# A change to a kernel

A Trainium2 kernel in raw Bass. Each change is traced through the code before it is run; then its result is given, and at the end why.

## The inputs

From the reference program:

~~~python
D_MODEL = 1024
BATCH = 1
SEQ = 256
DEPTH = 2
GRID_W = 64
CTX_LEN = 256
N_MIXERS = 3
NORM_EPS = 1e-6
CHUNK = 64
GLA_HEADS = 4
GLA_KEY = D_MODEL // 2
GLA_VAL = D_MODEL
GLA_DK = GLA_KEY // GLA_HEADS
GLA_DV = GLA_VAL // GLA_HEADS
GLA_RANK = 16
GLA_GATE_NORM = 16.0
GLA_IN = 2 * GLA_KEY + 2 * GLA_VAL + 2 * GLA_RANK
RW_HEAD = 64
RW_HEADS = D_MODEL // RW_HEAD
RW_DECAY_LORA = 64
RW_A_LORA = 64
RW_G_LORA = 160
RW_GN_EPS = 64e-5
MB_INNER = 2 * D_MODEL
MB_HEADDIM = 64
MB_HEADS = MB_INNER // MB_HEADDIM
MB_GROUPS = 4
MB_HPG = MB_HEADS // MB_GROUPS
MB_STATE = 128
MB_BC = MB_GROUPS * MB_STATE
MB_CONV_W = 5
MB_CONV_CH = MB_INNER + 2 * MB_BC
MB_IN = 2 * MB_INNER + 2 * MB_BC + 2 * MB_HEADS
D_FF = 2816
N_EXPERTS = 8
TOP_K = 2
D_FF_EXPERT = 3584
N_GLA = len(range(0, DEPTH, N_MIXERS))
N_RWKV = len(range(1, DEPTH, N_MIXERS))
N_MAMBA = len(range(2, DEPTH, N_MIXERS))
N_DENSE = len(range(0, DEPTH, 2))
N_MOE = len(range(1, DEPTH, 2))
~~~

The reference program's inputs, by name, type and shape:

~~~text
x: float32 [1, 256, 1024]
c: float32 [1, 1024]
ctx: float32 [1, 256, 1024]
c_ctx: float32 [1024]
mod_w: float32 [2, 1024, 6144]
mod_b: float32 [2, 6144]
norm_g: float32 [2, 4, 1024]
gla_w_in: float32 [1, 1024, 3104]
gla_w_g2: float32 [1, 2, 16, 512]
gla_b_g: float32 [1, 2, 512]
gla_norm_g: float32 [1, 256]
gla_w_out: float32 [1, 1024, 1024]
rw_mu: float32 [1, 6, 1024]
rw_w_rkv: float32 [1, 3, 1024, 1024]
rw_w_o: float32 [1, 1024, 1024]
rw_w0: float32 [1, 2, 1024]
rw_w1: float32 [1, 2, 1024, 64]
rw_w2: float32 [1, 2, 64, 1024]
rw_a0: float32 [1, 2, 1024]
rw_a1: float32 [1, 2, 1024, 64]
rw_a2: float32 [1, 2, 64, 1024]
rw_g1: float32 [1, 1024, 160]
rw_g2: float32 [1, 160, 1024]
rw_k_k: float32 [1, 1024]
rw_k_a: float32 [1, 1024]
rw_r_k: float32 [1, 16, 64]
rw_ln_g: float32 [1, 1024]
rw_ln_b: float32 [1, 1024]
mb_w_in: float32 [0, 1024, 5184]
mb_conv_w: float32 [0, 5, 3072]
mb_conv_b: float32 [0, 3072]
mb_dt_bias: float32 [0, 2, 32]
mb_a_log: float32 [0, 2, 32]
mb_d: float32 [0, 32]
mb_norm_g: float32 [0, 2048]
mb_w_out: float32 [0, 2048, 1024]
ff_w_gu: float32 [1, 1024, 5632]
ff_w_d: float32 [1, 2816, 1024]
moe_router: float32 [1, 1024, 8]
moe_w_gu: float32 [1, 8, 1024, 7168]
moe_w_d: float32 [1, 8, 3584, 1024]
~~~

## The kernel

This version passes the check below. Parts that the changes do not touch are left out, as marked.

~~~python
import concourse.bass as bass
from concourse import mybir
from contextlib import ExitStack
import numpy as np
F32 = mybir.dt.float32
ALU = mybir.AluOpType
ACT = mybir.ActivationFunctionType
AX = mybir.AxisListType
P = 128
D = 1024
KT = D // P
SEG = 256
TOK = 2 * SEG
CH = 64
# ... lines 15 to 32 left out
SC = SEG // CH
GW = 64
GRK = 160
DECAY = float(np.exp(-0.5))
# ... lines 37 to 42 left out
GCOLS = 896
# ... lines 44 to 48 left out
def hybrid_backbone(nc, A, out):
    ctx = ExitStack()
    with ctx:
# ... lines 52 to 57 left out
        ring_arena = sb("ring_arena", RING * SLOT + ARENA)
# ... lines 59 to 113 left out
        KK, KEY = at(0, SC, HP, CH), at(2048, SC, HP, CH)
        AA = [at(4096 + 2048 * d, SC, HP, CH) for d in range(2)]
        SG = [at(8192 + 2048 * d, SC, HP, CH) for d in range(2)]
# ... lines 117 to 124 left out
        WL, AL = at(24576, SEG), at(24832, SEG)
        LW1, LA1, LG1 = at(25088, KT, P), at(26112, KT, P), at(27136, KT, GRK)
        LW2, LA2 = at(28416, D), at(29440, D)
# ... lines 128 to 142 left out
        WORK = []
# ... lines 144 to 162 left out
        PG = at(11984, 2, CAP)
        PW = at(12208, 2, CAP)
        PWT = at(12432, SEG)
        YA = at(12688, 2, D)
        GAIN_ROW, GAIN_DIAG = sq[:, :], at(15600, KT, P)
        X_TM = X[:, :, 0:SEG].rearrange("p (t k) c -> p t k c", t=2)
        SS, MEAN_SQ, FIN_STD, FIN_RSTD = at(15552, 2, 2), at(15560, 2), at(15568, 2), at(15576, 2)
        RT = at(14736, KT, NE)
        LOG, SEL, EXL, RK0 = (at(14800 + 16 * n, 2, NE) for n in range(4))
        CMB, RK = (at(14864 + 16 * PARTS * n, 2, PARTS * NE) for n in range(2))
        GT, EQ = at(14960, 2, NE, NE), at(15088, 2, NE, NE)
        TRI = at(15216, NE, NE)
        SLOTS = at(15280, P)
        BEFORE = at(15408, P)
        MX = at(15536, 2)
        OT = at(15600, 2, D)
        OVER, BELOW, COUNT = (masks2[:, 16 * n:16 * n + MORE_PARTS] for n in range(3))
        EXPERT = masks2[:, 48:48 + MORE_PARTS].bitcast(mybir.dt.int32)
        more_i = masks2[:, 64:64 + 2 * MORE_ITEMS + 1].bitcast(mybir.dt.int32)
        MORE_ON, MORE_PART = masks2[:, 96:96 + MORE_ITEMS], masks2[:, 112:112 + MORE_ITEMS]
        PICK = masks2[:, 128:128 + MORE_ITEMS * MORE_PARTS].rearrange("p (a b) -> p a b", a=MORE_ITEMS)
        gu_slots = [ring_arena[:, GU_SLOT * i:GU_SLOT * i + GU_SLOT] for i in range(GU_RING)]
        wd_slots = [arena[:, 17664 + WD_SLOT * i:17664 + WD_SLOT * i + WD_SLOT] for i in range(WD_RING)]
        S = {n: sem(n) for n in (
            "x_in vec_in small_in consts zeroed "
            "ff_mm x_t x_t_out vec_t vec_out csil csil_zero mod_mm mod_copy mod_sel mod_add mod_out "
            "sq_ready sq_used std_ready nt_ready h_ready post_done "
# ... lines 190 to 196 stand in the diff
        def mod(layer, j, k, sg):
            c = 96 * layer + 2 * (8 * j + k) + (1 - sg)
            return mods[:, c:c + 1]
        def pre_gain(layer, sub, k, sg):
            c = (layer * 4 + 2 * sub) * 16 + 2 * k + (1 - sg)
            return gain[:, c:c + 1]
        def post_gain(layer, sub, k, sg):
            c = (layer * 4 + 2 * sub + 1) * 16 + 2 * k + (1 - sg)
            return gain[:, c:c + 1]
        def second_items(eng, item):
            eng.wait_ge(S["route"], 1)
            with eng.Fori(0, MORE_ITEMS) as x:
                over = eng.value_load(more_i[0:1, bass.ds(x, 1)], min_val=0, max_val=1)
                with eng.If(over > 0):
                    item(eng.value_load(more_i[0:1, bass.ds(x + MORE_ITEMS, 1)], min_val=0, max_val=MORE_PARTS - 1), x + NE)
            return eng.value_load(more_i[0:1, 2 * MORE_ITEMS:2 * MORE_ITEMS + 1], min_val=NE, max_val=NE + MORE_ITEMS)
        def two_banks(b):
            return banks[:, 512 * b:512 * b + 1024].rearrange("p (a b) -> p a b", a=HP)
        def scan_banks(d, half):
            return two_banks(4 * d + 2 * half)
        def pick(v, d, g):
            return v[:, g % SC if d == 0 else SC - 1 - g % SC, :, :]
        def flat4(v):
            return v[:, :, :, :].rearrange("p c a b -> p (c a b)")
        def by_chunk(bank):
            return bank[:, 0:SEG].rearrange("p (c t) -> p c t", c=SC)
        def tok_cols(sg):
            return slice(SEG * sg, SEG * sg + SEG)
        pe_s = [sem(f"scan_pe{d}") for d in range(2)]
        dv_s = [sem(f"scan_dve{d}") for d in range(2)]
# ... lines 227 to 241 left out
        def stream(name, views, said, start, step):
            first[name] = len(chunks)
            for i, v in enumerate(views):
                chunks.append(v)
                frees.append((S[said], start + step * (i + 1)))
        def mod_rounds(layer, r):
            w = A["mod_w"][layer]
            return [w[k * P:(k + 1) * P, 2048 * r:2048 * r + 2048].rearrange("(o p) n -> p o n", o=1) for k in range(KT)]
        stream("mod0", mod_rounds(0, 0), "mod_mm", 0, 1)
        w_in_gla = A["gla_w_in"][0]
# ... lines 252 to 258 left out
        stream("gla_o", cols256(A["gla_w_out"][0], 4), "pj", 41, 2)
        stream("mod3", mod_rounds(1, 0), "mod_mm", 24, 1)
        ffa, ffb = cols256(A["ff_w_gu"][0][:, 0:DFF], 11), cols256(A["ff_w_gu"][0][:, DFF:2 * DFF], 11)
# ... lines 262 to 264 left out
        ffd_views = [A["ff_w_d"][0].rearrange("(k p) n -> p k n", p=P)[:, 2 * i:2 * i + 2, :] for i in range(11)]
# ... lines 266 to 271 left out
        rkv = A["rw_w_rkv"][0]
# ... lines 273 to 276 left out
        for sg in range(2):
            for n, name in ((1, "k"), (2, "v")):
                stream(f"rw_{name}{sg}", cols256(rkv[n], 4), "pj", PJ1[sg] + 34 + 8 * "kv".index(name), 2)
        for i in range(4):
            stream(f"rw_r{i}", cols256(rkv[0], 4)[i:i + 1], "pj", PJ1[1] + 50 + 2 * i, 2)
            stream(f"mod5_{i}", mod_rounds(1, 2)[2 * i:2 * i + 2], "mod_mm", 40 + 2 * i, 1)
        stream("rw_o", cols256(A["rw_w_o"][0], 4), "pj", PROJ_END[1], 2)
        PE_STEPS, DV_STEPS, AC_STEPS, FR_STEPS = [], [], [], []
        for lat in range(2):
            PE_STEPS.append(["PK"] + ["Mrb"] * lat + ["LakV", "W"] + ["Mrk"] * lat + ["SA"] + ["y0", "y"] * lat + ["U"])
            DV_STEPS.append(["Lak"] + ["Mrb", "Mrk", "y"] * lat + ["U", "ST"])
            AC_STEPS.append(["Kt", "W", "SA"])
            FR_STEPS.append(["A0", "A"] + ["R"] * lat)
        LV_STEPS = [[f"L{l}" for l in range(6)]] * 2
        ZV_STEPS = [["Z0a", "Z0b"] + [f"{x}{l}" for l in range(5) for x in "St"] + ["S5a", "S5b"]] * 2
        ZA_STEPS = [[f"C{l}" for l in range(6)]] * 2
        class Steps:
            def __init__(self, steps, sems):
                self.steps, self.sems = steps, sems
            def value(self, lat, i, name):
                n = len(self.steps[lat])
                return SC * len(self.steps[0]) * lat + i * n + self.steps[lat].index(name) + 1
            def before(self, lat, i):
                return SC * len(self.steps[0]) * lat + i * len(self.steps[lat])
        PES, DVS, ACS, FRS = Steps(PE_STEPS, pe_s), Steps(DV_STEPS, dv_s), Steps(AC_STEPS, ac_s), Steps(FR_STEPS, fr_s)
        LVS, ZVS, ZAS = Steps(LV_STEPS, lv_s), Steps(ZV_STEPS, zv_s), Steps(ZA_STEPS, za_s)
        all_scanned = SC * (len(PE_STEPS[0]) + len(PE_STEPS[1]))
        def slot(cid, k):
            v = ring[:, (cid % RING) * SLOT:(cid % RING + 1) * SLOT]
            return v.rearrange("p (k n) -> p k n", k=k)
# ... lines 307 to 312 stand in the diff
                sp.dma_start(x_tm[:, 2 * n:2 * n + 2, :],
                             A[name][0].rearrange("(t p) d -> p t d", p=P)).then_inc(S["x_in"], 16)
            for n, pack in enumerate(PACKS):
                row = 0
                for name, rows in pack:
                    v = A[name]
                    while len(v.shape) > 2:
                        v = v.rearrange("a b ... -> (a b) ...")
                    if len(v.shape) == 2:
                        v = v.rearrange("a b -> (a b)")
                    sp.dma_start(packs[row:row + rows, n, :], v.rearrange("(r c) -> r c", c=P)).then_inc(S["vec_in"], 16)
                    row += rows
            for cid, src in enumerate(chunks):
                if cid >= RING:
                    sp.wait_ge(*frees[cid - RING])
                for lat, name in enumerate(("rw_k1", "rw_o")):
# ... lines 329 to 334 stand in the diff
                if cid == RING - 1:
                    sp.wait_ge(S["vec_out"], 3)
                    sp.wait_ge(S["x_t_out"], KT)
                    sp.wait_ge(S["zeroed"], 1)
                    for d in range(2):
                        sp.dma_start(W2[16 * d:16 * d + 16, d, :], A["gla_w_g2"][0, d]).then_inc(S["small_in"], 16)
            gu, wd = A["moe_w_gu"][0], A["moe_w_d"][0]
            def expert(e, n):
                for g in range(GROUPS):
                    for half in range(2):
                        col = half * FE + GCOLS * g
                        for kp in range(4):
                            u = 8 * g + 4 * half + kp
                            src = gu[e, 256 * kp:256 * kp + 256, col:col + GCOLS].rearrange("(k p) n -> p k n", p=P)
                            sp.wait_ge(S["gu_used"], GU_UNITS * n + u + 1)
                            sp.dma_start(gu_slots[u % GU_RING].rearrange("p (k n) -> p k n", k=2), src).then_inc(gu_in[u % GU_RING], 16)
                for u in range(WD_UNITS):
                    src = wd[e, SEG * u:SEG * u + SEG, :].rearrange("(k p) n -> p k n", p=P)
                    sp.wait_ge(S["wd_used"], WD_UNITS * n + u + 1)
                    sp.dma_start(wd_slots[u % WD_RING].rearrange("p (k n) -> p k n", k=2), src).then_inc(wd_in[u % WD_RING], 16)
            with sp.Fori(0, NE) as e:
                expert(e, e)
            def more(x, n):
                e = sp.value_load(EXPERT[0:1, bass.ds(x, 1)], min_val=0, max_val=NE - 1)
                expert(e, n)
            second_items(sp, more)
            for q in range(4):
                t, h = q // 2, q % 2
                sp.wait_ge(S["out_c"], q + 1)
                sp.dma_start(out[0, P * t:P * t + P, 512 * h:512 * h + 512],
                             OT[:, t, 512 * h:512 * h + 512]).then_inc(S["stored"], 16)
            sp.wait_ge(S["stored"], 64)
        @block.gpsimd
        def _(pool):
# ... lines 369 to 395 left out
            pool.wait_ge(S["post_done"], KT)
            for q in range(2):
                rows = slice(CH * q, CH * q + CH)
                def select(v, op, base, mult, pattern):
                    g.affine_select(out=v[rows], in_=v[rows], compare_op=op, fill=0.0, base=base,
                                    pattern=pattern, channel_multiplier=mult).then_inc(S["masks1"], 1)
                    count[0] += 1
                    pool.wait_ge(S["masks1"], count[0])
                if q == 0:
                    count = [0]
                    for v in [x for m in LM for x in m]:
                        link(g.memset(v, -1.0))
                    for v in STRICT + INCL + [EYE2]:
                        link(g.memset(v, 1.0))
                    link(g.memset(HEAD_ONES[:, :], 0.0))
                    link(g.memset(HEAD_ONES[0:CH, 0:CH], 1.0))
                    link(g.memset(HEAD_ONES[CH:P, CH:P], 1.0))
                select(STRICT[0], ALU.is_gt, 0, -1, [[1, CH]])
                select(STRICT[1], ALU.is_gt, 0, 1, [[-1, CH]])
                select(INCL[0], ALU.is_ge, 0, -1, [[1, CH]])
                select(INCL[1], ALU.is_ge, 0, 1, [[-1, CH]])
                select(EYE2, ALU.is_equal, 0, 1, [[-1, CH]])
                for m in range(6):
                    h, b, nb = 2 ** m, 2 ** (m + 1), CH // 2 ** (m + 1)
                    for w in range(2):
                        cols = LM[m][w].rearrange("p (n z) -> p n z", z=b)
                        link(g.memset(cols[rows, :, (0 if w == 0 else h):(h if w == 0 else b)], 0.0))
                        lo = h if w == 1 else 0
# ... lines 424 to 440 stand in the diff
            pool.dma_start(GW2A[:, :], A["rw_g2"][0, 0:P, :]).then_inc(S["rw_small"], 16)
            pool.dma_start(GW2B[0:GRK - P, :], A["rw_g2"][0, P:GRK, :]).then_inc(S["rw_small"], 16)
            pool.wait_ge(S["post_done"], 4 * KT)
            pool.dma_start(RT[:, :, :], A["moe_router"][0].rearrange("(k p) n -> p k n", p=P)).then_inc(S["rt_in"], 16)
            link(g.memset(TRI[:, :, :], 1.0))
            link(g.memset(BEFORE[:, :], 1.0))
            link(g.memset(YA[:, :, :], 0.0))
            link(g.memset(PWT[0:CAP, :], 0.0))
            g.affine_select(out=TRI[:, :, :], in_=TRI[:, :, :], compare_op=ALU.is_gt, fill=0.0, base=0,
                            pattern=[[1, NE], [-1, NE]], channel_multiplier=0).then_inc(S["consts"], 1)
            g.affine_select(out=BEFORE[:, :], in_=BEFORE[:, :], compare_op=ALU.is_gt, fill=0.0, base=0,
                            pattern=[[1, P]], channel_multiplier=-1).then_inc(S["consts"], 1)
            g.iota(SLOTS[:, :], pattern=[[1, P]], base=0, channel_multiplier=0, allow_small_or_imprecise_dtypes=True).then_inc(S["consts"], 1)
            pool.wait_ge(S["o_in"], HP)
            pool.wait_ge(S["b_mm"], HP)
            g.iota(EXPERT, pattern=[[0, PARTS - 1], [1, NE]], base=0, channel_multiplier=0).then_inc(S["consts"], 1)
        @block.tensor
        def _(pe):
            T = nc.tensor
            def stat(n, k, width, bank=7):
                pe.wait_ge(S["sq_ready"], KT * n + k + 1)
                T.matmul(ps[bank][:, 0:width], ones[:, :], sq[:, (k % 2) * TOK:(k % 2) * TOK + width],
                         start=(k == 0), stop=(k == KT - 1)).then_inc(S["sq_used"], 1)
            def norm_stats(n, width):
                for k in range(KT):
                    stat(n, k, width)
            pe.wait_ge(S["consts"], 6)
# ... lines 468 to 512 left out
            def project(cid, src, width, n_chunks, between=None, first_k=None):
                for i in range(n_chunks):
                    arrived(pe, cid + i)
                    w = slot(cid + i, KT)
                    for j in range(2):
# ... lines 518 to 520 left out
                        for k in range(KT):
                            if first_k and i + j == 0:
                                first_k(k)
                            ins = T.matmul(b[:, 0:width], w[:, k, j * P:j * P + P], src[:, k, :],
# ... lines 525 to 660 left out
                        for k in range(2):
                            ins = T.matmul(ps[4 * half + j // 2][:, cols], w[:, k, j * P:j * P + P],
                                           HID[:, 2 * i + k, tok_cols(half)], start=(i == 0 and k == 0 and j % 2 == 0),
                                           stop=(i == last and k == 1), skip_group_check=True)
                        if i == last and j % 2 == 1:
                            ins.then_inc(S["ffo"], 1)
                        if i < last and j == KT - 1:
                            ins.then_inc(S["ffd"], 1)
                        if half and i in (1, 3):
                            stat(3 + i // 2, j, SEG, 0)
                        if half and i == last and j >= 3:
                            stat(5, j - 3, SEG, 0)
                    if half and 2 <= i < last:
                        mod_step(4, i - 2, ps[1])
            for k in range(5, KT):
                stat(5, k, SEG, 0)
            pe.wait_ge(S["ffd_out"], KT)
            pe.wait_ge(S["masks1"], N_MASKS)
            jn = [0]
            def mix(sg):
                pe.wait_ge(S["mix_ready"], jn[0] + 1)
                jn[0] += 1
                return XJ[(jn[0] - 1) % 2]
            def hidden(w, cols, src):
                b = next_bank()
                for k in range(KT):
                    ins = T.matmul(b[0:cols, 0:SEG], w[:, k, :], src[:, k, :], start=(k == 0), stop=(k == KT - 1))
                ins.then_inc(S["pj"], 1)
# ... lines 689 to 696 stand in the diff
                    for d in range(2):
                        for p in range(HP):
                            T.matmul(next_bank()[:, 0:SEG], w2[CH * d:CH * d + CH, p * P:p * P + P],
                                     hid[CH * d:CH * d + CH, :], start=True, stop=True).then_inc(S["pj"], 1)
                            if sg == 0 and hid is AL and d == 1:
                                stat(6, p, SEG)
                    if sg == 0 and hid is WL:
                        mod_select(4, ps[6])
                project(first[f"rw_k{sg}"], mix(sg), SEG, 4)
                pe.wait_ge(S["mod_add"], 5)
                def key_norms(n):
                    for p in ((0,), (1, 2), (3, 4), (5, 6), (7,), (), (), ())[n]:
                        pe.wait_ge(S["k_sq"], HP * sg + p + 1)
                        if p >= 2 or sg:
                            pe.wait_ge(S["kn_max"], HP * sg + p - 1)
                        T.matmul(ps[6 + p % 2][:, 0:SEG], HEAD_ONES[:, :], sq[:, (p % 2) * TOK:(p % 2) * TOK + SEG],
                                 start=True, stop=True).then_inc(S["kn_mm"], 1)
                project(first[f"rw_v{sg}"], mix(sg), SEG, 4, key_norms)
                if sg:
                    src = mix(sg)
                    for i in range(4):
                        project(first[f"rw_r{i}"], src, SEG, 1)
                        if i == 0:
                            pe.wait_ge(S["kn_max"], 2 * HP)
# ... lines 721 to 726 stand in the diff
                pe.wait_ge(S["pj_out"], tile[0])
                pe.wait_ge(S["kn_done"], HP * (sg + 1))
            rows = [slice(0, CH), slice(CH, P)]
            def heads(d, half, lhs, rhs, cross, first=True, last=True):
                bank = scan_banks(d, half)
                for p in range(HP):
                    for r in range(2):
                        x = rhs[rows[r], p, :]
                        ins = T.matmul(bank[rows[1 - r if cross and p >= HP // 2 else r], p, 0:x.shape[-1]],
                                       lhs[rows[r], p, :], x, start=first and p % (HP // 2) == 0, stop=last,
                                       skip_group_check=True)
                return ins
            def raw(d, g):
                pe.wait_ge(fr_s[d], FRS.value(g // SC, g % SC, "A"))
                heads(d, 0, pick(AA[d], d, g), WORK[d][f"AI{g % 2}"], True).then_inc(raw_pe[d], 1)
            def level(d, lat, i, l):
                w = WORK[d]
                if l == 0:
                    pe.wait_ge(zv_s[d], ZVS.value(lat, i, "t0"))
                    pe.wait_ge(bt_act[d], SC * lat + i + 1)
                    heads(d, 0, w["SL"], w["Z0"], True).then_inc(lv_s[d], 1)
                elif l < 5:
                    pe.wait_ge(zv_s[d], ZVS.value(lat, i, f"t{l}"))
                    pe.wait_ge(za_s[d], ZAS.value(lat, i, f"C{l - 1}"))
                    heads(d, 0, w["SL"], w["ZT"], True).then_inc(lv_s[d], 1)
                else:
                    pe.wait_ge(zv_s[d], ZVS.value(lat, i, "S5b"))
                    pe.wait_ge(za_s[d], ZAS.value(lat, i, "C4"))
                    pe.wait_ge(ac_s[d], ACS.value(lat, i, "W"))
                    if lat:
                        pe.wait_ge(dv_s[d], DVS.value(lat, i, "Mrk"))
                    heads(d, 1, w["S5"], w["ZT"][:, :, CH:2 * CH], True).then_inc(lv_s[d], 1)
            def scan(lat, i):
                w = WORK
                g = SC * lat + i
                AI = [w[d][f"AI{g % 2}"] for d in range(2)]
# ... lines 763 to 768 left out
                for d in range(2):
                    pe.wait_ge(dv_s[d], DVS.before(lat, i))
                    heads(d, 1, KX[d], AI[d], True).then_inc(pe_s[d], 1)
                levels(1)
                if i < 2:
                    for d in range(2):
                        pe.wait_ge(dv_s[d], DVS.value(lat, i, "Lak"))
                        heads(d, 1, VT[:, i if d == 0 else SC - 1 - i], EYES, True).then_inc(S["vt"], 1)
                if lat:
                    for d in range(2):
                        pe.wait_ge(dv_s[d], DVS.value(lat, i, "Lak"))
# ... lines 780 to 782 left out
                        heads(d, 1, pick(AA[d], d, g), w[d]["R"], True).then_inc(pe_s[d], 1)
                levels(2)
                pe.wait_ge(S["vt_out"], 4 * lat + 2 * min(i, 1) + 2)
                for d in range(2):
                    pe.wait_ge(dv_s[d], DVS.value(lat, i, "Mrb" if lat else "Lak"))
                    heads(d, 1, w[d]["Lak"], V[d], False, last=False).then_inc(pe_s[d], 1)
                levels(3)
                for d in range(2):
                    pe.wait_ge(pe_s[d], PES.value(lat, i, "LakV"))
                    heads(d, 1, AI[d][:, :, 0:CH], w[d]["ST"], True, first=False).then_inc(pe_s[d], 1)
                levels(4)
                if lat:
                    for d in range(2):
                        pe.wait_ge(ac_s[d], ACS.value(lat, i, "W"))
                        heads(d, 1, KX[d], w[d]["R"], True).then_inc(pe_s[d], 1)
# ... lines 798 to 801 left out
                for d in range(2):
                    pe.wait_ge(za_s[d], ZAS.value(lat, i, "C5"))
                    heads(d, 1, w[d]["TT6"], w[d]["W"], False).then_inc(pe_s[d], 1)
                if lat:
                    for d in range(2):
                        pe.wait_ge(ac_s[d], ACS.value(lat, i, "SA"))
                        heads(d, 1, w[d]["ST"], w[d]["R"], False, last=False).then_inc(pe_s[d], 1)
                    for d in range(2):
                        pe.wait_ge(pe_s[d], PES.value(lat, i, "y0"))
                        heads(d, 1, V[d], w[d]["Mrk"], True, first=False, last=False)
                        heads(d, 1, w[d]["SA"], w[d]["Mrb"], True, first=False).then_inc(pe_s[d], 1)
                for d in range(2):
                    if lat:
                        pe.wait_ge(dv_s[d], DVS.value(lat, i, "y"))
                    else:
                        pe.wait_ge(ac_s[d], ACS.value(lat, i, "SA"))
                    heads(d, 1, w[d]["Kt"], V[d], True, last=False)
                    heads(d, 1, w[d][f"Bt{g % 2}"], w[d]["SA"], True, first=False).then_inc(pe_s[d], 1)
            for sg in range(2):
                segment(sg)
                if sg == 0:
                    pe.wait_ge(S["st_zero"], 2)
                pe.wait_ge(S["keys_b"], 4 * sg + 2)
                pe.wait_ge(S["ident_a"], 2 * (sg + 1))
                for d in range(2):
                    raw(d, SC * sg)
                pe.wait_ge(S["ident_z"], 6 * (sg + 1))
                pe.wait_ge(S["mod_add"], 5 + sg)
                pe.wait_ge(S["keys_b"], 4 * (sg + 1))
                for i in range(SC):
                    scan(sg, i)
            for d in range(2):
                pe.wait_ge(dv_s[d], DVS.before(1, SC))
            for p in range(HP):
                pe.wait_ge(S["u_ready"], p + 1)
                if p >= 2:
                    pe.wait_ge(S["b_out"], p - 1)
                T.matmul(by_chunk(ps[p % 2]), HEAD_ONES[:, :], U1[:, :, p, :], start=True, stop=True).then_inc(S["b_mm"], 1)
            for p in range(HP):
# ... lines 841 to 847 stand in the diff
                    pe.wait_ge(S["var_std"], p - 1)
                T.matmul(ps[4 + p % 2][:, 0:SEG], HEAD_ONES[:, :], sq[:, (p % 2) * TOK:(p % 2) * TOK + SEG],
                         start=True, stop=True).then_inc(S["var_mm"], 1)
                if p >= 2:
                    pe.wait_ge(S["o_in"], p - 1)
                T.matmul(ps[6 + p % 2][:, 0:SEG], GW2A[:, p * P:p * P + P], G1[:, :], start=True, stop=False)
                T.matmul(ps[6 + p % 2][:, 0:SEG], GW2B[0:GRK - P, p * P:p * P + P], G2, start=False,
                         stop=True).then_inc(S["gate_mm"], 1)
            pe.wait_ge(S["o_in"], HP)
            for i in range(4):
                arrived(pe, first["rw_o"] + i)
                w = slot(first["rw_o"] + i, KT)
                for j in range(2):
                    b = next_bank()
                    if 2 * i + j >= 2:
                        stat(7, 2 * i + j - 2, SEG)
                    for k in range(KT):
                        ins = T.matmul(by_chunk(b), w[:, k, j * P:j * P + P], YY[:, :, k, :],
                                       start=(k == 0), stop=(k == KT - 1))
                    ins.then_inc(S["pj"], 1)
            T.transpose(ps[6][:, 0:P], ident[:, :], ident[:, :]).then_inc(S["gu_used"], GU_RING)
            stat(7, 6, SEG)
            stat(7, 7, SEG)
            pe.wait_ge(S["pj_out"], tile[0])
            norm_stats(8, SEG)
            T.transpose(ps[5][:, 0:P], ident[:, :], ident[:, :]).then_inc(S["wd_used"], WD_RING)
            pe.wait_ge(S["h_ready"], 5 * KT)
            pe.wait_ge(S["consts"], 10)
# ... lines 876 to 972 left out
        def _(act):
# ... lines 974 to 979 left out
            def square(n, k, v, width):
                if KT * n + k >= 2:
                    act.wait_ge(S["sq_used"], KT * n + k - 1)
                dst = sq[:, (k % 2) * TOK:(k % 2) * TOK + width]
                if len(v.shape) == 3:
                    dst = dst.rearrange("p (s c) -> p s c", s=v.shape[1])
                C.activation(dst, v, ACT.Square).then_inc(S["sq_ready"], 1)
            def root(n, width, bank=7):
                act.wait_ge(S["sq_used"], KT * n + KT)
                C.activation(std[:, 0:width], ps[bank][:, 0:width], ACT.Sqrt, scale=1.0 / D, bias=EPS).then_inc(S["std_ready"], 1)
            def norm_stats(n, src, width, posts=None, bank=7):
                for k in range(KT):
                    if posts is not None:
                        act.wait_ge(S["post_done"], posts + k + 1)
                    square(n, k, src[:, k, :], width)
                root(n, width, bank)
            def modulate(m, dst, layer, sub, segs, src=None):
                for k in range(KT):
                    act.wait_ge(S["nt_ready"], KT * m + k + 1)
                    for q, sg in enumerate(segs):
                        v = ntmp[:, (k % 2) * TOK:(k % 2) * TOK + TOK] if src is None else src[:, k, :]
                        ins = C.activation(dst[:, k, q * SEG:(q + 1) * SEG], v[:, q * SEG:(q + 1) * SEG], ACT.Identity,
                                           scale=pre_gain(layer, sub, k, sg), bias=mod(layer, 3 * sub, k, sg))
# ... lines 1003 to 1015 left out
            def empty(dst, func=ACT.Copy, rows=P, width=TOK, **kw):
# ... lines 1017 to 1019 left out
                src = ps[n % 6][0:rows, 0:width]
                if len(dst.shape) == 3:
                    src = src.rearrange("p (c t) -> p c t", c=SC)
                C.activation(dst, src, func, **kw).then_inc(S["pj_out"], 1)
            for h in range(GH):
                empty(K[:, h, :])
            for h in range(GH):
                empty(Q[:, h, :], scale=float(GDK) ** -0.5)
            empty(GL[0:32, :], rows=32)
            def prep(d, between):
# ... lines 1030 to 1038 left out
                link(C.activation(E[:, :, :], E[:, :, :], ACT.Exp, scale=-1.0))
# ... lines 1040 to 1042 left out
                C.activation(E[:, :, :], LA[:, :, :], ACT.Exp, scale=1.0 / 16).then_inc(S["gla_prep_s"], 1)
                between(2)
                act.wait_ge(S["gla_prep_v"], 5 * d + 2)
                C.activation(E[:, :, :], LA[:, :, :], ACT.Exp, scale=-1.0 / 16).then_inc(S["gla_prep_s"], 1)
                between(3)
                act.wait_ge(S["gla_prep_v"], 5 * d + 4)
                C.activation(E[:, :, :], LA[:, :, :], ACT.Exp, scale=-1.0 / 16).then_inc(S["gla_prep_s"], 1)
# ... lines 1050 to 1062 left out
            for h in range(GH):
# ... lines 1064 to 1070 left out
                C.activation(std[:, :], ps[h % 2][:, :], ACT.Sqrt, scale=1.0 / GDV, bias=EPS).then_inc(S["fn_std"], 1)
# ... lines 1072 to 1100 left out
            modulate(2, HS[0], 1, 0, (0,))
            down_half(1, 5)
            def pairs(v, p):
                return v[:, :, p, :]
            def norm_root(sg, p):
                act.wait_ge(S["kn_max"], HP * sg + p + 1)
                q = slice((p % 2) * TOK, (p % 2) * TOK + SEG)
                C.activation(ntmp[:, q], ntmp[:, q], ACT.Sqrt).then_inc(S["kn_sqrt"], 1)
            def segment(sg):
                for hid, func, base, dst in ((WL, ACT.Tanh, "rw_w0", SG), (AL, ACT.Copy, "rw_a0", AA)):
                    empty(hid[:, :], func, width=SEG)
                    for d in range(2):
                        for p in range(HP):
                            col = VEC[base] + HP * d + p
                            if sg == 0 and hid is AL and d == 1:
                                act.wait_ge(S["post_done"], 2 * KT + p + 1)
                                square(6, p, X[:, p, tok_cols(1)], SEG)
                            empty(pairs(dst[d], p), ACT.Sigmoid, width=SEG, bias=vecs[:, col:col + 1])
                if sg == 0:
                    root(6, SEG)
                    act.wait_ge(S["kam"], 1)
                    act.wait_ge(S["mix_ready"], 4)
                    act.wait_ge(S["pj_out"], tile[0])
                    for dst, a in ((KD[0], AA[0]), (KD_TMP, AA[1])):
                        for p in range(HP):
                            k = VEC["rw_k_a"] + p
                            C.activation(dst[:, :, p, :], a[:, :, p, :], ACT.Identity, scale=vecs[:, k:k + 1],
                                         bias=KAM[:, p:p + 1]).then_inc(S["rates"], 1)
# ... lines 1129 to 1137 stand in the diff
                    n = tile[0]
                    act.wait_ge(S["pj"], n + 1)
                    if p >= 2:
                        act.wait_ge(S["kn_mm"], HP * sg + p - 1)
                    col = VEC["rw_k_k"] + p
                    C.activation(sq[:, (p % 2) * TOK:(p % 2) * TOK + SEG], ps[n % 6][:, 0:SEG], ACT.Square,
                                 scale=vecs[:, col:col + 1]).then_inc(S["k_sq"], 1)
                    empty(pairs(KEY, p), width=SEG)
                    if p >= 2:
# ... lines 1147 to 1152 stand in the diff
                    act.wait_ge(S["mix_ready"], 10)
                    for p in range(HP):
                        empty(pairs(RR, p), width=SEG)
                    act.wait_ge(S["mod_mm"], 6 * KT)
                    C.copy(mod_rows[5], ps[6][:, :]).then_inc(S["mod_copy"], 1)
                    empty(G1[:, :], ACT.Sigmoid, width=SEG)
                    empty(G2, ACT.Sigmoid, rows=GRK - P, width=SEG)
                act.wait_ge(S["pj_out"], tile[0])
                act.wait_ge(S["kn_done"], HP * (sg + 1))
            def scan(lat, i):
                w = WORK
                g = SC * lat + i
                def level_out(l):
                    for d in range(2):
                        act.wait_ge(zv_s[d], ZVS.value(lat, i, f"S{l + 1}" if l < 4 else "S5b"))
                        half = slice(0 if l < 4 else CH, 2 * CH)
                        C.copy(w[d]["ZT"][:, :, half], scan_banks(d, 0)[:, :, half]).then_inc(za_s[d], 1)
                level_out(0)
                for d in range(2):
                    act.wait_ge(pe_s[d], PES.value(lat, i, "PK"))
                    C.copy(w[d]["Kt"], scan_banks(d, 1)[:, :, CH:2 * CH]).then_inc(ac_s[d], 1)
                level_out(1)
                if i < 2:
                    for d in range(2):
                        act.wait_ge(S["vt"], 4 * lat + 2 * i + d + 1)
                        C.copy(V_TOK[i if d == 0 else SC - 1 - i], scan_banks(d, 1)[:, :, 0:CH]).then_inc(S["vt_out"], 1)
                level_out(2)
                level_out(3)
                for d in range(2):
                    act.wait_ge(pe_s[d], PES.value(lat, i, "W"))
                    C.activation(w[d]["W"], scan_banks(d, 1)[:, :, 0:CH], ACT.Copy, scale=-1.0).then_inc(ac_s[d], 1)
                level_out(4)
                for d in range(2):
                    act.wait_ge(lv_s[d], LVS.value(lat, i, "L5"))
                    act.wait_ge(pe_s[d], PES.before(lat, i))
                    C.activation(w[d]["TT6"], scan_banks(d, 1)[:, :, 0:CH], ACT.Copy, scale=-1.0).then_inc(za_s[d], 1)
                for d in range(2):
                    act.wait_ge(pe_s[d], PES.value(lat, i, "SA"))
# ... lines 1191 to 1197 left out
            def identities():
# ... lines 1199 to 1202 left out
                for d in range(2):
                    C.activation(WORK[d]["S5"], EYES, ACT.Copy, scale=-1.0).then_inc(S["ident_z"], 1)
                for d in range(2):
                    C.copy(WORK[d]["AI1"][:, :, CH:2 * CH], EYES).then_inc(S["ident_z"], 1)
            for sg in range(2):
# ... lines 1208 to 1212 left out
                for d in range(2):
                    act.wait_ge(dv_s[d], DVS.before(sg, SC))
            for p in range(HP):
# ... lines 1216 to 1222 left out
                C.activation(std[:, 0:SEG], ps[4 + p % 2][:, 0:SEG], ACT.Sqrt, scale=1.0 / CH, bias=64e-5).then_inc(S["var_std"], 1)
# ... lines 1224 to 1242 left out
            C.activation(EXL[:, :, :], EXL[:, :, :], ACT.Exp).then_inc(S["ex_out"], 1)
# ... lines 1244 to 1263 left out
            for t in range(2):
                for h in range(2):
                    act.wait_ge(S["sc_out"], 4 * items + 2 * t + h + 1)
                    C.activation(ntmp[:, 512 * h:512 * h + 512], YA[:, t, 512 * h:512 * h + 512], ACT.Square,
                                 scale=D ** -0.5, accum_out=SS[:, t, h:h + 1]).then_inc(S["fin_ss"], 1)
# ... lines 1269 to 1273 left out
        def _(dve):
# ... lines 1275 to 1283 left out
            def normalise(n, m, src, width):
                get_rstd(n, width)
                for k in range(KT):
                    if KT * m + k >= 2:
                        dve.wait_ge(S["h_ready"], KT * m + k - 1)
                    Vv.tensor_tensor(ntmp[:, (k % 2) * TOK:(k % 2) * TOK + width], src[:, k, :], rstd[:, 0:width],
                                     ALU.mult).then_inc(S["nt_ready"], 1)
            def post(n, src, width, layer, sub, segs):
                get_rstd(n, width)
                for k in range(KT):
                    link(Vv.tensor_tensor(src[:, k, :], src[:, k, :], rstd[:, 0:width], ALU.mult))
                    for q, sg in enumerate(segs):
                        cols = tok_cols(sg)
                        ins = Vv.scalar_tensor_tensor(X[:, k, cols], src[:, k, q * SEG:(q + 1) * SEG],
# ... lines 1298 to 1467 left out
            def segment(sg):
# ... lines 1469 to 1472 left out
                for j in (1, 4, 2, 3, 0, 5)[:4 + 2 * sg]:
# ... lines 1474 to 1483 left out
                    ins.then_inc(S["mix_ready"], 1)
# ... lines 1485 to 1497 left out
                if sg:
                    rates(1)
                    directions(1)
                    link(Vv.tensor_tensor(flat4(U1), flat4(KD[0]), flat4(KD[1]), ALU.add))
# ... lines 1502 to 1507 left out
            def sums(sg):
                dve.wait_ge(S["pj_out"], PJ1[sg] + 17)
                for d in range(2):
                    for c in range(SC):
                        v = SG[d][:, c, :, :].rearrange("p a b -> p (a b)")
# ... lines 1513 to 1515 left out
            def rates(sg):
                dve.wait_ge(S["mix_ready"], 4 + 6 * sg)
                dve.wait_ge(S["pj_out"], KEY_PJ[sg])
                for dst, a in ((KD[0], AA[0]), (KD_TMP, AA[1])):
                    for p in range(HP):
                        k = VEC["rw_k_a"] + p
                        ins = Vv.tensor_scalar(dst[:, :, p, :], a[:, :, p, :], vecs[:, k:k + 1], KAM[:, p:p + 1], ALU.mult, ALU.add)
                link(ins)
            def grown(tensors, sg):
                for n, v in enumerate(tensors):
                    dve.wait_ge(S["e3"], 2 * sg + n % 2 + 1)
                    ins = Vv.tensor_tensor(flat4(v), flat4(v), flat4(E3[n % 2]), ALU.mult)
# ... lines 1528 to 1531 left out
            def blank():
                dve.wait_ge(S["masks1"], N_MASKS)
# ... lines 1534 to 1541 left out
            def fronts(sg):
                dve.wait_ge(S["pj"], PROJ_END[sg] - sg)
                dve.wait_ge(S["kn_done"], HP * (sg + 1))
                dve.wait_ge(S["e2"], 2 * (sg + 1))
                for d in range(2):
                    front(d, SC * sg)
            def directions(sg):
                dve.wait_ge(S["pj_out"], KEY_PJ[sg] + HP)
                dve.wait_ge(S["kn_done"], HP * (sg + 1))
                for v, by in ((AA[0], KK), (AA[1], KK), (KD[0], KEY), (KEY, KD_TMP)):
                    ins = Vv.tensor_tensor(flat4(v), flat4(v), flat4(by), ALU.mult)
                    if sg == 0:
                        ins.then_inc(S["keys_b"], 1)
                    if sg == 0 and v is AA[1]:
# ... lines 1556 to 1558 left out
            def keys(sg):
                for p in range(HP + 1):
                    if p < HP:
                        q = slice((p % 2) * TOK, (p % 2) * TOK + SEG)
                        dve.wait_ge(S["kn_mm"], HP * sg + p + 1)
                        if p >= 2:
                            dve.wait_ge(S["kn_rcp"], HP * sg + p - 1)
                        Vv.tensor_scalar(ntmp[:, q], ps[6 + p % 2][:, 0:SEG], 1e-24, None, ALU.max).then_inc(S["kn_max"], 1)
                    if p >= 1:
                        o = p - 1
                        q = slice((o % 2) * TOK, (o % 2) * TOK + SEG)
                        dve.wait_ge(S["kn_sqrt"], HP * sg + o + 1)
                        dve.wait_ge(S["kn_done"], HP * sg + o)
                        Vv.reciprocal(rstd[:, 0:SEG], ntmp[:, q]).then_inc(S["kn_rcp"], 1)
                        dve.wait_ge(S["kn_rcp"], HP * sg + o + 1)
                        dve.wait_ge(S["pj_out"], KEY_PJ[sg] + o + 1)
                        col = VEC["rw_k_k"] + o
                        Vv.scalar_tensor_tensor(KK[:, :, o, :], KEY[:, :, o, :], vecs[:, col:col + 1],
                                                rstd[:, 0:SEG].rearrange("p (c t) -> p c t", c=SC),
                                                ALU.mult, ALU.mult).then_inc(S["kn_done"], 1)
# ... lines 1579 to 1582 left out
            def front(d, g):
                lat, i = g // SC, g % SC
                ai, kk, e2 = WORK[d][f"AI{g % 2}"], pick(KK, d, g), pick(SG[d], d, g)
                to, frm, edge = (slice(1, CH), slice(0, CH - 1), 0) if d == 0 else (slice(0, CH - 1), slice(1, CH), CH - 1)
                Vv.tensor_copy(ai[:, :, edge:edge + 1], kk[:, :, edge:edge + 1]).then_inc(fr_s[d], 1)
                Vv.tensor_tensor(ai[:, :, to], kk[:, :, to], e2[:, :, frm], ALU.mult).then_inc(fr_s[d], 1)
            def reading(d, g):
                Vv.tensor_tensor(WORK[d]["R"], pick(RR, d, g), pick(SG[d], d, g), ALU.mult).then_inc(fr_s[d], 1)
            def level_mask(d, lat, i, l, src):
                w = WORK[d]
                Vv.tensor_tensor(w["S"], src, over(LM[l][d]), ALU.mult).then_inc(zv_s[d], 1)
# ... lines 1594 to 1611 left out
            def scan(lat, i):
                w = WORK
                g = SC * lat + i
                def masked(d, name, mask):
                    dve.wait_ge(pe_s[d], PES.value(lat, i, "PK" if name == "Lak" else name))
                    Vv.tensor_tensor(w[d][name], scan_banks(d, 1)[:, :, 0:CH], over(mask), ALU.mult).then_inc(dv_s[d], 1)
# ... lines 1618 to 1646 left out
                if lat:
                    for d in range(2):
                        dve.wait_ge(pe_s[d], PES.value(lat, i, "y"))
                        y = pick(YY, d, i)
                        Vv.tensor_tensor(y, y, scan_banks(d, 1)[:, :, 0:CH], ALU.add).then_inc(dv_s[d], 1)
                        if i < SC - 1:
                            reading(d, g + 1)
                for d in range(2):
                    st = w[d]["ST"]
                    dve.wait_ge(pe_s[d], PES.value(lat, i, "U"))
                    Vv.tensor_tensor(st, st, scan_banks(d, 1)[:, :, 0:CH], ALU.add).then_inc(dv_s[d], 1)
                    last = CH - 1 if d == 0 else 0
                    dve.wait_ge(dv_s[d], DVS.value(lat, i, "U"))
                    Vv.tensor_tensor(st, st, pick(SG[d], d, g)[:, :, last:last + 1].to_broadcast([P, HP, CH]), ALU.mult).then_inc(dv_s[d], 1)
# ... lines 1661 to 1678 left out
            for d in range(2):
                dve.wait_ge(dv_s[d], DVS.before(1, SC))
# ... lines 1681 to 1809 left out
_INS = ["x", "c", "ctx", "c_ctx", "mod_w", "mod_b", "norm_g", "gla_w_in", "gla_w_g2", "gla_b_g", "gla_norm_g",
        "gla_w_out", "rw_mu", "rw_w_rkv", "rw_w_o", "rw_w0", "rw_w1", "rw_w2", "rw_a0", "rw_a1", "rw_a2", "rw_g1",
# ... lines 1812 to 1825 left out
~~~

## The check

Each version is built for the chip and then run in the instruction-level simulator with its race detector on. The run must end, and the outputs must be finite and agree with the reference within bounds. A version can fail by a data race, a semaphore race, a deadlock, NaN or inf, wrong values, a read of memory that it has not written, or a refusal by the build. The simulator fills memory that was never written with NaN and refuses most reads of bytes that still belong to an earlier tile.

## Change 1, to the kernel above

~~~diff
--- before.py
+++ after.py
@@ -190,7 +190,7 @@
             "pj pj_out gla_prep_v gla_prep_s kd_t kd_t_out "
             "att att_out att_m sup snew sinter y_out fn_sq fn_ss fn_std fn_done "
             "ff_sil ff_hid ffd ffo ffd_out "
-            "rw_small mix_ready k_sq kn_mm kn_max kn_sqrt kn_rcp kn_done masks1 "
+            "rw_small lw_in la_in lg_in mix_ready k_sq kn_mm kn_max kn_sqrt kn_rcp kn_done masks1 "
             "sums kam rates e3 e2 keys_b ident_a ident_z vt vt_out st_zero u_ready b_mm b_out mean_mm mean_sub var_sq var_mm var_std yn gate_mm o_in "
             "h_tm h_tm_out rt_in logits ex_in ex_out sel pos route pg xg xg_out sil hh pwt pwt_out yd_out sc sc_out res_t res_out gain_diag gain_mm gain_out fin_ss fin_ms fin_std gu_used wd_used "
             "v_chain s_chain p_chain out_t out_c stored").split()}
@@ -307,6 +307,13 @@
         def arrived(eng, cid):
             eng.wait_ge(w_in[cid % RING], 16 * (cid // RING + 1))
         block = ctx.enter_context(nc.Block())
+        def lora_weights(eng):
+            for said, w1, w1_in, w2, w2_in in (("lw_in", LW1, "rw_w1", LW2, "rw_w2"), ("la_in", LA1, "rw_a1", LA2, "rw_a2")):
+                for d in range(2):
+                    eng.dma_start(w1[:, :, CH * d:CH * d + CH],
+                                  A[w1_in][0, d].rearrange("(k p) n -> p k n", p=P)).then_inc(S[said], 16)
+                eng.dma_start(w2[:, :], A[w2_in][0].rearrange("a b n -> (a b) n")).then_inc(S[said], 16)
+            eng.dma_start(LG1[:, :, :], A["rw_g1"][0].rearrange("(k p) n -> p k n", p=P)).then_inc(S["lg_in"], 16)
         @block.sync
         def _(sp):
             for n, name in enumerate(("ctx", "x")):
@@ -329,6 +336,9 @@
                     if cid == first[name]:
                         for d in range(2):
                             sp.wait_ge(dv_s[d], DVS.before(lat, SC))
+                            sp.wait_ge(pe_s[d], PES.before(lat, SC))
+                        if lat == 0:
+                            lora_weights(sp)
                 kk, cc = src.shape[1], src.shape[2]
                 dst = ring[:, (cid % RING) * SLOT:(cid % RING) * SLOT + kk * cc].rearrange("p (k n) -> p k n", k=kk)
                 sp.dma_start(dst, src).then_inc(w_in[cid % RING], 16)
@@ -424,17 +434,7 @@
                         select(cols, ALU.is_ge, -lo, 1, [[-b, nb], [0, b]])
                         select(cols, ALU.is_ge, lo + h - 1, -1, [[b, nb], [0, b]])
             assert count[0] == N_MASKS
-            for sg in range(2):
-                if sg == 1:
-                    for d in range(2):
-                        pool.wait_ge(pe_s[d], PES.before(0, SC))
-                        pool.wait_ge(dv_s[d], DVS.before(0, SC))
-                for dst, src in ([(LW1[:, :, CH * d:CH * d + CH], A["rw_w1"][0, d].rearrange("(k p) n -> p k n", p=P)) for d in range(2)]
-                                 + [(LA1[:, :, CH * d:CH * d + CH], A["rw_a1"][0, d].rearrange("(k p) n -> p k n", p=P)) for d in range(2)]
-                                 + [(LG1[:, :, :], A["rw_g1"][0].rearrange("(k p) n -> p k n", p=P)),
-                                    (LW2[:, :], A["rw_w2"][0].rearrange("a b n -> (a b) n")),
-                                    (LA2[:, :], A["rw_a2"][0].rearrange("a b n -> (a b) n"))]):
-                    pool.dma_start(dst, src).then_inc(S["rw_small"], 16)
+            lora_weights(pool)
             for d in range(2):
                 pool.wait_ge(pe_s[d], all_scanned)
                 pool.wait_ge(dv_s[d], DVS.before(1, SC))
@@ -689,8 +689,8 @@
             def segment(sg):
                 if sg == 0:
                     pe.wait_ge(S["mod_copy"], 5)
-                pe.wait_ge(S["rw_small"], 16 * 7 * (sg + 1))
                 for w1, w2, hid in ((LW1, LW2, WL), (LA1, LA2, AL)):
+                    pe.wait_ge(S["lw_in" if hid is WL else "la_in"], 48 * (sg + 1))
                     hidden(w1, P, mix(sg))
                     pe.wait_ge(S["pj_out"], tile[0])
                     pe.wait_ge(S["std_ready"], 6)
@@ -721,6 +721,7 @@
                         for k in (2 * i, 2 * i + 1):
                             mod_step(5, k, ps[6])
                     src = mix(sg)
+                    pe.wait_ge(S["lg_in"], 32)
                     hidden(LG1[:, :, 0:P], P, src)
                     hidden(LG1[:, :, P:GRK], GRK - P, src)
                     mod_select(5, ps[6])
@@ -841,7 +842,7 @@
                 if p >= 2:
                     pe.wait_ge(S["mean_sub"], p - 1)
                 T.matmul(by_chunk(ps[2 + p % 2]), HEAD_ONES[:, :], YY[:, :, p, :], start=True, stop=True).then_inc(S["mean_mm"], 1)
-            pe.wait_ge(S["rw_small"], 16 * 16)
+            pe.wait_ge(S["rw_small"], 16 * 2)
             for p in range(HP):
                 pe.wait_ge(S["var_sq"], p + 1)
                 if p >= 2:
@@ -1129,9 +1130,6 @@
                 for d in range(2):
                     act.wait_ge(S["sums"], 2 * SC * sg + SC * (d + 1))
                     C.activation(flat4(E3[d]), flat4(SG[d]), ACT.Exp, scale=DECAY).then_inc(S["e3"], 1)
-                for d in range(2):
-                    act.wait_ge(S["e3"], 2 * sg + d + 1)
-                    C.activation(flat4(SG[d]), flat4(SG[d]), ACT.Exp, scale=-DECAY).then_inc(S["e2"], 1)
                 if sg == 0:
                     modulate(3, HS[1], 1, 0, (1,))
                 for p in range(HP):
@@ -1147,6 +1145,9 @@
                         norm_root(sg, p - 2)
                 norm_root(sg, HP - 2)
                 norm_root(sg, HP - 1)
+                for d in range(2):
+                    act.wait_ge(S["e3"], 2 * sg + d + 1)
+                    C.activation(flat4(SG[d]), flat4(SG[d]), ACT.Exp, scale=-DECAY).then_inc(S["e2"], 1)
                 for p in range(HP):
                     empty(pairs(VT, p), width=SEG)
                 if sg:
~~~

### Trace

**Step 1, the hunks in order.**
- Semaphore list: adds `lw_in`, `la_in`, `lg_in`.
- New function `lora_weights(eng)`: seven DMAs. Three signal `lw_in` (LW1 twice, LW2), three signal `la_in` (LA1 twice, LA2), and one signals `lg_in` (LG1).
- Sync loop: at `first["rw_k1"]` and `first["rw_o"]` an added wait on `pe_s[d]`; at `rw_k1` also `lora_weights(sp)`.
- Pool: the loop of 14 DMAs on `rw_small`, with its waits, becomes one `lora_weights(pool)`.
- PE segment: the `rw_small` wait of 112 per segment becomes 48*(sg+1) on `lw_in` or `la_in`.
- PE, `if sg`: new wait `lg_in` 32 before LG1 is used.
- PE tail: `rw_small` 256 becomes 32.
- ACT segment: the two `e2` exponentials on SG move from before the key squares to after the last `norm_root`.

**Step 2, the counts.** The old `rw_small` total was 14 DMAs plus GW2A and GW2B: 16*16 = 256. Now only GW2A and GW2B signal it in the printed lines, giving 32, and the PE tail waits for `16 * 2`. `lw_in` receives 48 from pool and 48 from SP, and PE waits for 48 and then 96. `la_in` has the same counts. `lg_in` receives 16 and 16, and PE waits once for 32. Every wait asks for a value that is reached.

**Step 3, does the SP wait create a cycle?** At `first["rw_k1"]` SP waits for `dv_s[d]` at `DVS.before(0, SC)`, which is 4 chunks * 3 steps = 12, and for `pe_s[d]` at `PES.before(0, SC)` = 4*5 = 20. The lat 0 steps for PE are PK, LakV, W, SA, U. DVE's last "ST" of chunk 3 follows a wait on PE's "U" of chunk 3, which is value 20. So the added wait is already implied by the `dv_s` wait that stood there. The chunks scan 0 needs, `rw_k0` and `rw_v0`, are named for the earlier segment; their stream lines are left out. PE's segment 1 needs the LoRA weights first and `rw_k1` after them, which is SP's issue order. No new cycle appears.

**Step 4, can a wait on `lw_in` or `la_in` be met by the wrong increments?** In segment 0 PE waits for 48. SP's three increments are issued only after `pe_s` reaches 20, and PE reaches that after passing both waits of 48. The first 48 can therefore only be pool's. The second wait of 96 is the sum of all six. Both are sound. The first loads of LW1, LW2, LA1 and LA2 have landed before PE reads them, and so before SP rewrites them: load, wait 48, matmuls, scan 0, `pe_s` 20, SP reload.

**Step 5, does the same chain hold for LG1?** Pool's single pass ends with `eng.dma_start(LG1[:, :, :], ...).then_inc(S["lg_in"], 16)`. The waits on `lg_in` in the printed code number exactly one: `pe.wait_ge(S["lg_in"], 32)`, placed under `if sg:`. Segment 0 never waits for `lg_in` at 16. Before the change, `pe.wait_ge(S["rw_small"], 16 * 7 * (sg + 1))` at sg = 0 required 112, and that covered the LG1 load too. With that line removed, PE leaves segment 0 on `lw_in` 48 and `la_in` 48 alone.

SP then issues its own LG1 load after `dv_s` 12 and `pe_s` 20. What orders pool's LG1 write before this second write of the same bytes, `at(27136, KT, GRK)`, 8*160 = 1280 columns on 128 partitions? Candidates:
- Issue order on pool: the load is issued after LA2, so `la_in` at 48 says nothing about LG1 having landed.
- Queue order: the two loads are on different queues, pool and SP. The Trainium skill's page on DMA says that two DMAs are not ordered even through the same engine, and that the completion semaphore is the ordering an author has.
- A pool instruction after the load that something else waits for: the next is `pool.wait_ge(pe_s[d], all_scanned)`, far later, and it does not wait for `lg_in`.
- SP's ring waits: the printed `frees` entries name `pj` and `mod_mm`, signalled by PE. PE observes nothing of `lg_in` before its wait of 32.

None of them orders the pair. Two DMA writes to LG1 may be in flight together. The bytes are equal, since both read `A["rw_g1"][0]`, but the accesses stay unordered.

**Step 6, can scan 0 touch LG1 while the first load is open?** The LoRA weights are reloaded after scan 0, which suggests that its work buffers lie over them. The `WORK` layout is left out, so this overlap is not established. If present, it would give a second race of the same origin. The pair in Step 5 needs no unseen address.

**Step 7, the third LG1 access.** PE reads LG1 after `lg_in` 32, the sum of both loads, so the read is ordered after both writes. Only the write pair is open. In time, pool's load would normally finish long before scan 0 ends, so the values would probably be right. A detector that follows semaphores would still report the pair.

**Step 8, the second `lora_weights` against other users.** The old pool round waited for `pe_s` and `dv_s` at `before(0, SC)`. SP waits for the same four values before it issues. ACT's scan copies feed PE's "U" or PE steps that precede it. So the LW and LA reloads keep their old protection.

**Step 9, the moved `e2`.** The E2 activation reads and writes SG after `e3`, as before. It now follows `norm_root(sg, 7)`, which needs `kn_max` 8*(sg+1) from DVE's `keys`. Does DVE wait for `e2` before `keys` finishes? The printed consumer, `fronts`, waits for `pj`, then `kn_done`, then `e2`, so its `e2` wait comes after the keys. `keys` needs `kn_mm`, `kn_sqrt`, `kn_rcp` and `pj_out` values, all produced before the moved block: the KEY evacuation stands in the p loop ahead of it. The DVE call order in segment is left out, and so is the tail of `grown`; no printed line shows a cycle. PE's value projections may fill their banks and then hold until ACT empties VT after the block, but the last key norm that the block waits on is issued before value tile 4, ahead of any such hold.

**Step 10, the GW2 tail.** GW2A and GW2B are issued after `pe_s` reaches `all_scanned`, and PE waits for `rw_small` 32 before using them. The wait has no other contributors in the printed lines. It closes.

**Step 11, weighing.** The counts, the `lw_in` and `la_in` chains and the moved exponentials hold on the printed lines. The LG1 double load has no wait between its writes on any schedule, and a detector based on ordering should report it when SP reloads LG1 at `rw_k1`, or earlier if scan 0's buffers overlap it. The forecast is a data race on LG1 between pool's load and a later write, first of all SP's reload.

Verdict before the run: it fails with a data race (chance of passing: 8 in 100).

### Result

The version failed with a data race.

~~~text
RaceCondition: Single-core race (core 0)
WRITE(ring_arena) without proper synchronization with prior op WRITE(ring_arena) that updates lg_in to 16, but this WRITE only waited on lg_in >= 0. The prior op is SDMA packets on SWDGE queue 0 (qPoolDynamic) engines 0,1,2,3,4,5,6,7,8,9,10,11,12,13,14,15 (#6 on engine 0).
Prior Instruction I-1416 :  PL DMACopy out=[dt.float32@ring_arena_set+39424:[[44288, 128], [160, 8], [1, 160]]] in=[dt.float32@in_rw_g1_set:[[160, 128], [20480, 8], [1, 160]]] queue=qPoolDynamic mode=Copy oob_is_err=True cce_op=AluOpType.bypass single_packet=False ant_dge_precooked=False  update:S[lg_in]+=16
Current Instruction I-11825 : ACT Activation wait:S[scan_pe1]>=3 out=[dt.float32@ring_arena_set+39424:[[44288, 128], [1, 512]]] in=[dt.float32@banks_set+3072:[[4096, 128], [128, 8], [1, 64]], 0, -1, 0] func=ActivationFunctionType.Copy  update:S[scan_act1]++1
~~~

## Trying a fix

Steps 5 and 6 found it: pool's LG1 load (`lg_in` to 16, offset 39424) is never waited for, and ACT's 512-column copy behind `scan_pe1` 3 overwrites it. The repair makes PE wait for 16 before `rw_k0`, ahead of scan 0 and SP's reload, yet after the LoRA matmuls.

~~~diff
--- before.py
+++ after.py
@@ -703,4 +703,6 @@
                     if sg == 0 and hid is WL:
                         mod_select(4, ps[6])
+                if sg == 0:
+                    pe.wait_ge(S["lg_in"], 16)
                 project(first[f"rw_k{sg}"], mix(sg), SEG, 4)
                 pe.wait_ge(S["mod_add"], 5)
~~~

PE now observes `lg_in` 16 before any scan step, so `scan_pe1` 3 carries that order to ACT, and `pe_s` 20 carries it to SP's reload. SP's increment is ordered after the new wait, so 16 counts only pool's load, and 32 still counts both. Pool's load depends on nothing that PE does later, so no cycle appears. The remaining risk is a fault in segment 1, which the first run did not reach, chiefly around the moved `e2`. Chance of passing: 86 in 100.

The patched version stopped with an error in the simulator.

~~~text
RuntimeError: Attempt to update semaphore #146 lw_in but it's being used by a software dma
~~~

### A second try, on top of the first

The LG1 race no longer stops the run; a fault that it hid now shows. The message says that `lw_in` is updated while it belongs to a software DMA. `lora_weights(pool)` signals it first, on the software queue that the first message named `qPoolDynamic`; `lora_weights(sp)` at `rw_k1` then signals it from SP's hardware queue. The change set this off by giving both calls the same three semaphores, so `la_in` and `lg_in` have the same slip. A repair can give each semaphore one kind of queue. Separate names would cost up to three more semaphores. Issuing the first round from SP too costs none: at `rw_k0`, after `masks1` reaches `N_MASKS`, which hands SP what pool had waited for. Counts stay unchanged.

~~~diff
--- before.py
+++ after.py
@@ -333,4 +333,7 @@
                 if cid >= RING:
                     sp.wait_ge(*frees[cid - RING])
+                if cid == first["rw_k0"]:
+                    sp.wait_ge(S["masks1"], N_MASKS)
+                    lora_weights(sp)
                 for lat, name in enumerate(("rw_k1", "rw_o")):
                     if cid == first[name]:
@@ -435,5 +438,4 @@
                         select(cols, ALU.is_ge, lo + h - 1, -1, [[b, nb], [0, b]])
             assert count[0] == N_MASKS
-            lora_weights(pool)
             for d in range(2):
                 pool.wait_ge(pe_s[d], all_scanned)
~~~

All three semaphores now take increments from SP alone. PE uses the LoRA weights before `rw_k0`, so SP's issue order matches, and the masks need nothing from segment 0; no cycle appears. The second round still follows `pe_s` 20, after the waits for 48, 48 and 16. The risks are an ordering among left-out lines that rested on pool's queue, and segment 1 with the moved `e2`, which may still hide a fault. Chance of passing: 82 in 100.

The patched version passed the check.

The run in the simulator reports no race, semaphore conflict or deadlock on the paths it executed, with the moved `e2` kept; the patched version was not run on a chip. The `lg_in` 16 wait supplies the missing order: a cure. Given up is pool's early first round: it already stood after pool's last wait on `masks1`, and it now also follows SP's ring turn at `rw_k0`. Pool's program order puts all its earlier waits before the last `masks1` increment; which waits those are stands partly in left-out lines. The first try's "never waited for" holds for segment 0 only: PE's wait for 32 in segment 1 counts pool's load too, but comes after ACT has written W.

## Why change 1 failed

The rule that decides the case comes from the Trainium skill's page on DMA: only the full completion increment shows that a load has landed. Before the change, PE's `pe.wait_ge(S["rw_small"], 16 * 7 * (sg + 1))` observed all seven loads at sg 0, and PE's later increments carried that order to ACT, even though segment 0 never read `LG1`.

The second rule comes from the second message: the simulator refuses a hardware DMA's update of a semaphore that a software DMA is using. Before the change, pool issued both LoRA rounds on `rw_small`, so the software and hardware queues shared no semaphore for these loads.

On a chip a late packet could overwrite W before PE reads it; that is not run, and the long gap makes it unlikely in time.

The trace in hindsight. The forecast of a data race on `LG1` was right. Step 5 decided it: segment 0 never waits for `lg_in`, so pool's write stays open.

Step 7 is false in "Only the write pair is open": ACT's write of W to 512 of `LG1`'s columns is open too. Step 11 is false in "first of all SP's reload": the reported access is ACT's write in chunk 0, before SP's `pe_s` 20.

Step 3 is false in "their stream lines are left out": the loop that calls `stream(f"rw_{name}{sg}", ...)` for both segments is printed, and it puts `rw_k0` and `rw_v0` ahead of `rw_k1`.

Steps 2 and 4 count the increments rightly, and each wait in Step 4 is met only by the increments it means. What Step 4 missed is that pool and SP signal the same semaphore, which the simulator refuses; so Step 11's statement that the `lw_in` and `la_in` chains hold is true of their order only. The race hid this in the first run.

Step 6 rested on the left-out `WORK` layout; the message settles that overlap. SP's reload pair was open also on the printed lines, but no run reached it unordered; PE's wait for 16 closes both. Step 9 left the DVE call order open; the patched version keeps the moved exponentials, so the simulator accepts them.

To carry over. When one semaphore wait is split by buffer, list every DMA the old wait covered and check that each is still awaited before its bytes are reused, even where the loaded data is not read in that phase. When the loads are also split between engines, check that no semaphore is signalled by both a software and a hardware DMA queue.
